# A change to a kernel

A Trainium2 kernel in raw Bass. Each change is traced through the code before it is run; then its result is given, and at the end why.

## The inputs

From the reference program:

~~~python
D_MODEL = 1024
BATCH = 1
SEQ = 1024
DEPTH = 1
D_MIX = D_MODEL
M_HEADS = 4
M_DH = 96
M_W = M_HEADS * M_DH
M_CHUNK = 64
M_CONV = 4
A_HEADS = 6
A_KV = 2
A_DH = 64
A_W = A_HEADS * A_DH
A_KVW = A_KV * A_DH
WINDOW = 128
S_HEADS = 4
S_DH = 64
S_W = S_HEADS * S_DH
S_BLOCK = 128
EPS = 1e-6
SPLITS = (M_W, M_W, M_HEADS, M_HEADS, M_W,
          A_W, A_KVW, A_KVW, A_W,
          S_W, S_W, S_W, S_W)
N_IN = int(sum(SPLITS))
OFFSETS = tuple(int(o) for o in np.cumsum(SPLITS)[:-1])
DEPTH_2 = 2
N_EVEN = (DEPTH_2 + 1) // 2
N_ODD = DEPTH_2 // 2
NSA_HEADS = 8
HEAD_DIM = 64
KV_GROUPS = 2
HEADS_PER_GROUP = NSA_HEADS // KV_GROUPS
N_BRANCH = 3
CMP_BLOCK = 32
CMP_STRIDE = 16
CMP_HIDDEN = 128
SEL_BLOCK = 64
SEL_TOPK = 8
WINDOW_2 = 512
Q_BLOCK = 128
FORCE_BONUS = 1e4
NEG = -1e30
POOL_WIDTH = D_MODEL // 2
POOL_WINDOWS = (2, 4, 8, 16)
POOL_GROUPS = len(POOL_WINDOWS)
POOL_GROUP_DIM = POOL_WIDTH // POOL_GROUPS
NSA_WIDTH = NSA_HEADS * HEAD_DIM
CONV_WIDTH = 31
def setup_inputs(seed=0):
    out = dict(first_inputs(seed))
    for name, value in second_inputs(seed + 1).items():
        if name != "x":
            out[name + "_2"] = value
    return out
def setup_inputs(seed=0):
    import zlib
    import numpy as np
    out = dict(_drawn_inputs(seed))
    spreads = {}
    factors = {'g_post': 2.948,
     'm_conv_b': 6.396,
     'm_b_i': 64.0,
     'm_norm_g': 4.623,
     'm_skip': 7.615,
     'a_sinks': 43.937,
     'cmp_pos_k_2': 29.645,
     'conv_b_pw1_2': 6.078,
     'conv_b_dw_2': 3.332,
     'conv_ln_b_2': 6.388,
     'conv_b_pw2_2': 3.951,
     'cmp_pos_v_2': 3.131}
    for name, (base, spread) in spreads.items():
        noise = np.random.default_rng([zlib.crc32(name.encode()), seed]).standard_normal(out[name].shape)
        drawn = base * np.exp(spread * noise) if base else spread * noise
        out[name] = __import__('jax').numpy.asarray(drawn.astype(out[name].dtype))
    for name, factor in factors.items():
        out[name] = (out[name] * factor).astype(out[name].dtype)
    return out
~~~

## The kernel

This version passes the check below. Parts that the changes do not touch are left out, as marked.

~~~python
import concourse.bass as bass
from concourse import mybir
from contextlib import ExitStack
F32 = mybir.dt.float32
F32R = mybir.dt.float32r
ALU = mybir.AluOpType
ACT = mybir.ActivationFunctionType
AX = mybir.AxisListType
P = 128
S = 1024
D = 1024
KC = D // P
TB = S // P
EPS = 1e-6
# ... lines 15 to 38 left out
SLOT = KC * VGW
(V_C, V_BMOD, V_GPRE, V_GPOST, V_MIX, V_FFN, V_BPW1, V_BDW, V_LNG, V_LNB, V_BPW2) = (
    0, 8, 32, 40, 48, 64, 80, 96, 104, 112, 120)
V_WDW, V_FINAL = 128, 376
V_CW, V_CB, V_NG, V_SKIP, V_PS = 384, 400, 404, 408, 412
V_POS = 416
N_COLS = 448
# ... lines 46 to 49 left out
def build(nc, x, c, w_mod, b_mod, g_pre, g_post, w_in, m_conv_w, m_conv_b, m_wq, m_wk, m_b_i, m_b_f,
# ... lines 51 to 55 left out
    with ExitStack() as ctx:
# ... lines 57 to 65 left out
        def sem(name):
            return ctx.enter_context(nc.semaphore(name))
        A_RING = 4 * KC * S
        A_SC = A_RING + 4 * 2 * SLOT
        A_SMALL = A_SC + 4 * 4 * S
        A_MAIN = A_SMALL + 4352
        A_BIG = A_MAIN + 4 * KC * S
        A_DISTS = A_BIG + 4 * FC * S
        xt = place("xt", [P, KC, S], 0)
        qt = place("qt", [P, N_H, S], 0, F32R)
        ring = place("ring", [P, 2, SLOT], A_RING)
        ring_parts = place("ring_parts", [P, 2, SLOT], A_RING, F32R)
        sc = place("sc", [P, 4, S], A_SC)
        cols = place("cols", [P, N_COLS], A_SMALL)
        ident = place("ident", [P, P], A_SMALL + 1792)
        ones = place("ones", [P, P], A_SMALL + 2304)
        stat = place("stat", [P, 16, 4], A_SMALL + 2816)
        misc = place("misc", [P, 288], A_SMALL + 3072)
        ht = place("ht", [P, KC, S], A_MAIN)
# ... lines 85 to 89 left out
        h_part = [place("h_" + part_, [P, KC, S], A_MAIN + 32768 * p_, F32R) for p_, part_ in enumerate(("high", "low"))]
        w_part = [place("w_" + part_, [P, 2, KC * GC], A_MAIN + 65536 + 16384 * p_, F32R)
                  for p_, part_ in enumerate(("high", "low"))]
        act_part = [place("act_" + part_, [P, 2, 2, S], A_MAIN + 98304 + 16384 * p_, F32R)
                    for p_, part_ in enumerate(("high", "low"))]
# ... lines 95 to 98 left out
        ps = ctx.enter_context(nc.psum_tensor("ps", [P, 4096], F32))
        def bank(b, n=1):
            return ps[:, 512 * b:512 * (b + n)]
        def part(a, shape=None, parts=P):
            n = 1
            for s_ in shape:
                n *= s_
            v = big[0:parts, a:a + n]
            if len(shape) == 2:
                return v.rearrange("p (a b) -> p a b", a=shape[0])
# ... lines 109 to 114 stand in the diff
        mz = part(9216, (M_H, S), M_D)
        cu = place("cu", [M_D, M_H, S], 0)
        mkt = place("mkt", [M_D, M_H, S], 16384)
        mk = part(5120, (TB, M_H, M_D))
        qk = part(8192, (2, M_H, M_D), M_D)
        mu = part(13312, (M_H, S + 3), M_D)
# ... lines 121 to 147 left out
        vb = part(20768, (N_G, P))
        hid = part(21024, (2, N_CMP + 1))
        hbias = part(21152, (2,))
        cdist = part(21156, (TB, N_CMP))
        force = part(21664, (TB, 16))
        imp = part(21792, (16 * 6,))
# ... lines 154 to 160 stand in the diff
        root_sum, root_col = misc[:, 272:280], misc[:, 280:288]
        w2k, w2v = misc[:, 64:192], misc[:, 192:256]
        zp = part(8192, (KC, 2, HALF))
        zc = zp[:, :, :, 0:S // 2]
        flat_sc = sc[:, :, :].rearrange("p a b -> p (a b)")
        tap_tiles = flat_sc[:, 0:3 * CONV_W * 32].rearrange("p (c t n) -> p c t n", c=3, t=CONV_W)
# ... lines 167 to 170 left out
        sum_taps = part(22144, (N_EVEN, KC))
        s = Signals()
        s.w_used = sem("w_used")
        s.par_in = sem("par_in")
        s.x_in = sem("x_in")
        s.small_in = sem("small_in")
# ... lines 177 to 186 stand in the diff
        s.rs_made = sem("rs_made")
        s.rs_wide = sem("rs_wide")
        s.sum_done = sem("sum_done")
        s.h_mul = sem("h_mul")
        s.h_hi = sem("h_hi")
        s.h_ok = sem("h_ok")
# ... lines 193 to 275 left out
        s.cmp_h2 = sem("cmp_h2")
        s.cmp_copied = sem("cmp_copied")
        s.pool_d = sem("pool_d")
        s.pool_mm = sem("pool_mm")
        s.mean_done = sem("mean_done")
# ... lines 281 to 290 stand in the diff
        T_YM = len(tiles)
        tiles += [1] * 2
        T_OUT = len(tiles)
        tiles += [1] * 2
        T_NIN = len(tiles)
        NIN_TILES = "kv_c w1 q q w1 k v u u".split()
        tiles += [{"kv_c": 1, "w1": 1, "q": 4, "k": 2, "v": 2, "u": 1}[kind] for kind in NIN_TILES]
        T_POOL = len(tiles)
        tiles += [1]
        T_MIX = len(tiles)
        tiles += [1] * KC
        T_F = []
        T_F.append(len(tiles)); tiles += [1] * G_T
        T_PW1 = len(tiles)
        tiles += [1] * 2 * KC
        T_PW2 = len(tiles)
        tiles += [1] * KC
        T_F.append(len(tiles)); tiles += [1] * G_T
        arrives = [16 * sum(tiles[t % 2:t + 1:2]) for t in range(len(tiles))]
        SPLIT = [T_MIX <= t for t in range(len(tiles))]
        def splits(t):
            return sum(SPLIT[0:t + 1])
        def freed(t):
# ... lines 314 to 319 stand in the diff
            return [ring_parts[:, t % 2, KC * P * (1 + p_):KC * P * (2 + p_)] for p_ in range(2)]
        def slot(t, parts=P):
            return ring[0:parts, t % 2, :]
        def tile_of(t, k, n):
            return slot(t)[:, 0:k * n].rearrange("p (k n) -> p k n", k=k)
# ... lines 325 to 366 left out
        def nsa_table():
            units, banks, pieces, turns, rows = [], [0] * 4, 0, 0, 0
            for o, i in enumerate(NSA_ORDER):
                for br, kind in enumerate(("cmp", "win", "sel")):
# ... lines 371 to 408 left out
        N_PAR = 21
# ... lines 410 to 433 left out
        def _(sp):
            def load(dst, src, arrived):
                sp.dma_start(dst, src).then_inc(arrived, 16)
            for half in range(2):
                load(big[:, 4096 * half:4096 * half + 4096].rearrange("p (t d) -> p t d", d=D),
# ... lines 439 to 445 stand in the diff
            load(r0[V_GPRE:V_GPRE + 8, :], g_pre[0].rearrange("(a b) -> a b", b=P), s.par_in)
            load(r0[V_GPOST:V_GPOST + 8, :], g_post[0].rearrange("(a b) -> a b", b=P), s.par_in)
            load(r0[V_MIX:V_MIX + 16, :], mix_norm_2.rearrange("l (a b) -> (l a) b", b=P), s.par_in)
            load(r0[V_FFN:V_FFN + 16, :], ffn_norm_2.rearrange("l (a b) -> (l a) b", b=P), s.par_in)
            load(r0[V_BPW1:V_BPW1 + 16, :], conv_b_pw1_2[0].rearrange("(a b) -> a b", b=P), s.par_in)
            load(r0[V_BDW:V_BDW + 8, :], conv_b_dw_2[0].rearrange("(a b) -> a b", b=P), s.par_in)
            load(r0[V_LNG:V_LNG + 8, :], conv_ln_g_2[0].rearrange("(a b) -> a b", b=P), s.par_in)
            load(r0[V_LNB:V_LNB + 8, :], conv_ln_b_2[0].rearrange("(a b) -> a b", b=P), s.par_in)
            load(r0[V_BPW2:V_BPW2 + 8, :], conv_b_pw2_2[0].rearrange("(a b) -> a b", b=P), s.par_in)
            wdw = conv_w_dw_2[0].rearrange("t (a b) -> (t a) b", b=P)
            load(r1, wdw[0:P, :], s.par_in)
            load(r2[0:120, :], wdw[P:248, :], s.par_in)
            load(r2[120:128, :], final_norm_2.rearrange("(a b) -> a b", b=P), s.par_in)
            sp.wait_ge(s.const_ok, 1)
            load(r3[0:16, 0:96], m_conv_w[0].rearrange("t (a b) -> (t a) b", b=96), s.par_in)
            load(r3[16:20, 0:96], m_conv_b[0].rearrange("(a b) -> a b", b=96), s.par_in)
            load(r3[20:24, 0:96], m_norm_g[0].rearrange("(a b) -> a b", b=96), s.par_in)
            load(r3[24:28, 0:96], m_skip[0].rearrange("(a b) -> a b", b=96), s.par_in)
            load(r3[28:32, :], pool_scale_2[0].rearrange("(a b) -> a b", b=P), s.par_in)
            for i, pos in enumerate((cmp_pos_k_2, cmp_pos_v_2)):
                load(r4[16 * i:16 * i + 16, :], pos[0].rearrange("(i two) d -> i (two d)", two=2), s.par_in)
            load(misc[0:4, 0:1], m_b_i[0].rearrange("(h o) -> h o", o=1), s.small_in)
            load(misc[0:4, 1:2], m_b_f[0].rearrange("(h o) -> h o", o=1), s.small_in)
            load(misc[:, 2:8], a_sinks[0:1, :].to_broadcast([P, A_H]), s.small_in)
            load(w2k[:, 0:64], cmp_k_w2_2[0], s.small_in)
            load(w2k[:, 64:128], cmp_k_w2_2[0], s.small_in)
            load(w2v, cmp_v_w2_2[0], s.small_in)
# ... lines 473 to 478 stand in the diff
                w, at, pairs = tile_of(t, KC, sum(n for _, n in pieces)), 0, []
                for c0, n in pieces:
# ... lines 481 to 488 stand in the diff
            sp.wait_ge(s.mod_done, 1)
            load(qk[:, 0], m_wq[0].rearrange("h d e -> d h e"), s.qk_in)
            load(qk[:, 1], m_wk[0].rearrange("h d e -> d h e"), s.qk_in)
            joined(T_AZ, win_v, ((C_AZ, A_W),))
            joined(T_SZ, win_v, ((C_SZ, S_W),))
# ... lines 494 to 499 left out
            for i in range(2):
                t = T_YM + i
                tile(t, (slot(t, M_D)[:, 0:2048].rearrange("p (k n) -> p k n", k=4),
                         w_out[0][0:M_W, 512 * i:512 * i + 512].rearrange("(k p) n -> p k n", p=M_D)))
            for i in range(2):
                t = T_OUT + i
                tile(t, (tile_of(t, 5, 512), w_out[0][M_W:D, 512 * i:512 * i + 512].rearrange("(k p) n -> p k n", p=P)))
            done = {"w1": 0, "q": 0, "u": 0}
            for at, kind in enumerate(NIN_TILES):
# ... lines 509 to 512 left out
                elif kind == "k":
                    joined(t, nin_v, ((768, 128), (1024, 128)))
                elif kind == "v":
                    joined(t, nin_v, ((896, 128), (1152, 152)))
                elif kind == "u":
                    joined(t, nin_v, ((1304 + 256 * i, 256),))
                elif kind == "q":
# ... lines 520 to 527 left out
            tile(t, (slot(t)[:, 0:512].rearrange("p (g e) -> p g e", g=4), pool_w_2[0].rearrange("g c e -> c g e")))
# ... lines 529 to 532 left out
            def ffn_tiles(l):
# ... lines 534 to 537 left out
                for m in range(2):
                    sp.wait_ge(s.g_out, (J_MIX, J_PW2)[l] + 7 + m)
                tile(t0, (tile_of(t0, KC, GC), gv[:, :, 0:GC]))
                tile(t0 + 1, (tile_of(t0 + 1, KC, GC), uv[:, :, 0:GC]))
                with nc.sync.Fori(0, (G_N - 1) // 2) as i:
                    for r in range(2):
                        for j in range(3):
                            t = t0 + 2 + 3 * r + j
                            sp.wait_ge(s.w_split, i * 6 + (W_S[l] + t - 1 - t0))
                            dst = tile_of(t, KC, GC) if j < 2 else tile_of(t, 2, D)
                            src = ((gv, uv)[j][:, :, bass.ds(i * (2 * GC) + GC * (r + 1), GC)] if j < 2
                                   else dv[:, bass.ds(i * 4 + 2 * r, 2), :])
                            load(dst, src, w_ready[t % 2])
                t = t0 + LAST
                tile(t, (tile_of(t, 2, D), dv[:, FC - 2:FC, :]))
# ... lines 553 to 555 left out
            for i in range(KC):
                for j in range(2):
                    t = T_PW1 + 2 * i + j
                    c0 = (D if j == 0 else 0) + P * i
                    tile(t, (tile_of(t, KC, P), p1_v[:, :, c0:c0 + P]))
            for i in range(KC):
                t = T_PW2 + i
                if i < 2:
                    sp.wait_ge((s.gate_out, s.up_out)[i], N_PW + KC)
                tile(t, (tile_of(t, KC, P), p2_v[:, :, P * i:P * i + P]))
            ffn_tiles(1)
            with nc.sync.Fori(0, TB // 2) as i:
                for j in range(2):
                    sp.wait_ge(s.out_ready, i * 2 + (j + 1))
                    sp.dma_start(out[0].rearrange("(t p) d -> p t d", p=P)[:, bass.ds(i * 2 + j, 1), :],
                                 sc[:, j:j + 1, :]).then_inc(out_done[j], 16)
            for j in range(2):
                sp.wait_ge(out_done[j], 16 * TB // 2)
        @block.tensor
        def _(pe):
            mm = pe.matmul
            def need(t):
                pe.wait_ge(w_ready[t % 2], arrives[t])
# ... lines 579 to 582 left out
            def feature_chunk(j, w, kk, src, m, norm=None, between=None):
                o = group(j)
                for half in range(2):
                    if half and between is not None:
                        between()
                    for k in range(kk):
                        if norm is not None and half == 0:
                            pe.wait_ge(s.h_ok, H_OK[norm] + k + 1)
                        last = mm(o[0:m, 512 * half:512 * half + 512], w(k), src(k)[:, 512 * half:512 * half + 512],
                                  start=k == 0, stop=k == kk - 1)
                last.then_inc(s.g_out, 1)
# ... lines 594 to 608 stand in the diff
                last.then_inc(s.tr_done, 1)
            def spread(n):
                pe.wait_ge(s.rs_made, n + 1)
                for t in range(TB):
                    last = mm(ps[:, 3072 + P * t:3072 + P * t + P], root_col[:, t:t + 1].to_broadcast([P, P]), ident[:, :],
                              start=True, stop=True)
                last.then_inc(s.rs_wide, 1)
            def norm_sum(n):
                pe.wait_ge(s.sq_used, 8 * n + 8)
                for t in range(TB):
                    last = mm(ps[:, 3072 + t:3073 + t], sc[:, 2, P * t:P * t + P], ones[:, 0:1], start=True, stop=True)
                last.then_inc(s.sum_done, 1)
# ... lines 621 to 631 stand in the diff
            def wide(t, n, c0, m, count, norm=None):
                w = tile_of(t, KC, n)
                for i in range(count):
                    feature_chunk(j[0], lambda k: w[:, k, c0 + m * i:c0 + m * i + m], KC, hs, m,
                                  norm if i == 0 else None)
                    j[0] += 1
            def tokens(t, n, c0, m, per, stride):
                w = tile_of(t, KC, n)
                for i in range(TB // per):
                    o = group(j[0])
                    for b in range(per):
                        for k in range(KC):
                            last = mm(o[:, stride * b:stride * b + m], ht[:, k, P * (per * i + b):P * (per * i + b) + P],
# ... lines 645 to 647 left out
            def gates_turned():
                pe.wait_ge(g_free[0], (J_IN + 4) // 2 + 1)
                for g in range(2):
                    for t in range(TB):
                        last = pe.transpose(ps[0:4, 2048 + 1024 * g + P * t:2048 + 1024 * g + P * t + P],
                                            gi[:, t, 4 * g:4 * g + 4], ident[:, :])
                last.then_inc(s.gates_up, 1)
            def rows_turned():
                pe.wait_ge(s.rows_d, 1)
                for t in range(TB):
                    pe.transpose(ps[:, 2048 + P * t:2048 + P * t + P], sc[:, 0, P * t:P * t + P], ident[:, :])
                for h in range(M_H):
                    last = mm(ps[:, 3072 + TB * h:3072 + TB * h + TB], selr[:, h, :], mrow[:, 2, :], start=True, stop=True)
                last.then_inc(s.rowcols, 1)
            def filled(n):
# ... lines 663 to 671 left out
                last = mm(bank(6 + f % 2)[0:m, :], tile_of(t, KC, width)[:, k, m * c_:m * c_ + m],
                          ht[:, k, 512 * (f % 2):512 * (f % 2) + 512], start=k == 0, stop=k == KC - 1)
# ... lines 674 to 695 left out
            for n in range(2 * M_H):
# ... lines 697 to 702 left out
                for half in range(2):
                    last = mm(ps[0:M_D, 1024 * (n % 2) + 512 * half:1024 * (n % 2) + 512 * half + 512],
# ... lines 705 to 707 left out
            for t in range(TB):
                if t >= 2:
                    pe.wait_ge(s.ktok_copied, t - 1)
                for h in range(M_H):
                    last = mm(ps[:, 2048 + 512 * (t % 2) + M_D * h:2048 + 512 * (t % 2) + M_D * h + M_D],
# ... lines 713 to 716 left out
            for t in range(TB):
                for h in range(M_H):
                    mm(ps[:, P * h:P * h + P], mkt[:, h, P * t:P * t + P], mq[:, h, P * t:P * t + P],
                       start=True, stop=True)
                for h in range(M_H):
                    last = mm(ps[:, 512 + P * h:512 + P * h + P], selr[:, h, :], sc[0:4, 1, P * t:P * t + P],
# ... lines 723 to 728 left out
                for h in range(M_H):
                    mm(ps[:, 2048 + 97 * h:2048 + 97 * h + 97], mq[:, h, P * t:P * t + P], ct[:, h, :],
                       start=True, stop=True)
                for h in range(M_H):
                    mm(ps[0:M_D, 1024 + 97 * h:1024 + 97 * h + 97], mk[:, t, h, :], mv[:, t, h, :],
# ... lines 734 to 736 left out
                for h in range(M_H):
                    last = mm(ps[:, 2560 + 97 * h:2560 + 97 * h + 97], sc[:, 3 * (t % 2), P * h:P * h + P],
# ... lines 739 to 742 left out
            for n in range(2 * M_H):
# ... lines 744 to 746 left out
                for b in range(4):
                    last = pe.transpose(ps[0:M_D, 2048 + 512 * (n % 2) + P * b:2048 + 512 * (n % 2) + P * b + P],
                                        mv[:, 4 * half + b, h, 0:M_D], ident[:, :])
# ... lines 750 to 979 left out
            def split_mm(o, part_, w, rows, start, stop):
                return mm(o, w, rows, start=start and part_ == 0, stop=stop and part_ == 2)
            def gates_and_ups(l, i, group_, norm=None):
                q = 3 * group_ - 1 if group_ else 0
                n = N_F[l] + 2 * group_
                for kind in range(2):
# ... lines 986 to 995 left out
                    for k, m, half in order:
                        if norm is not None and kind == 0 and m + half == 0:
                            pe.wait_ge(s.h_ok, H_OK[norm] + k + 1)
                        for p_, (wp_, rp_) in enumerate(PASSES):
# ... lines 1000 to 1003 left out
            def downs(l, i, group_, after):
# ... lines 1005 to 1009 left out
                for c_ in range(KC):
# ... lines 1011 to 1014 left out
                    for half in range(2):
                        for k in range(2):
                            for p_, (wp_, rp_) in enumerate(PASSES):
# ... lines 1018 to 1034 left out
            def tap_sums(c_, parity):
                n = PE_CONV[c_]
                for t in range(CONV_W):
                    plane, m = (t + parity) % 2, (t + parity) // 2
                    for i in range(4):
                        rows = slice(32 * i, 32 * i + 32)
                        j_ = t % 4
                        last = mm(bank(4 * parity + i)[32 * j_:32 * j_ + 32, :], tap_tiles[rows, c_, t, :],
                                  zp[rows, n, plane, m:m + 512], start=t < 4, stop=t >= CONV_W - 4)
                last.then_inc(s.conv_out, 1)
            def fold(c_, parity):
                pe.wait_ge(s.conv_taken, 2 * c_ + 2 - parity)
                for i in range(4):
                    last = mm(bank(4 * parity)[32 * i:32 * i + 32, :], stacked, quarter_sums[4 * parity + i],
# ... lines 1049 to 1051 left out
            for c_, n in enumerate(PE_CONV):
# ... lines 1053 to 1062 left out
            for k in range(KC):
# ... lines 1064 to 1067 left out
                for half in range(2):
                    last = mm(bank(2 + half), ones[:, :], zc[:, k, half, :], start=k == 0, stop=k == KC - 1)
# ... lines 1070 to 1080 left out
            for t in range(TB):
                if t >= 2:
                    pe.wait_ge(s.out_ready, t - 1)
                for k in range(KC):
                    last = pe.transpose(ps[:, 1024 * (t % 2) + P * k:1024 * (t % 2) + P * k + P],
                                        ht[:, k, P * t:P * t + P], ident[:, :])
                last.then_inc(s.ft_done, 1)
        @block.scalar
        def _(a):
            f = a.activation
            chained = [0]
            def chain(ins):
# ... lines 1093 to 1100 stand in the diff
                f(sc[:, k % 2, :], src[:, k, :], ACT.Square).then_inc(s.sq_ready, 1)
            def root(n, eps=EPS):
# ... lines 1103 to 1112 stand in the diff
                a.wait_ge(s.h_mul, k + 1)
                f(ht[:, k, :], ht[:, k, :], ACT.Identity, bias=misc[:, 16 + k:17 + k]).then_inc(s.h_ok, 1)
            def copy_out(j, jobs):
                for outs, m, per, stride, pieces, funcs, scale in jobs:
                    a.wait_ge(s.g_out, j + 1)
                    src = bank(2 * (j % 2), 2)[0:m, :]
                    for i, (o, func) in enumerate(zip(outs, funcs)):
# ... lines 1120 to 1129 left out
            a.dma_start(x_kept, xt[:, :, :]).then_inc(s.x_spilled, 16)
            w8 = A_D ** -0.5
            cp = lambda o, fn=ACT.Copy, sc_=1.0, m=P: ([o], m, 0, 0, None, [fn], sc_)
            def silu(h):
                a.wait_ge(s.conv_done, h + 1)
                f(cu[:, h, :], cu[:, h, :], ACT.Silu, bias=cols[0:M_D, V_CB + h:V_CB + h + 1]).then_inc(s.cu_ok, 1)
            copied = [0]
            def fill_copies(upto):
                while copied[0] < upto // 8:
# ... lines 1139 to 1141 left out
                    f(o, bank(6 + n % 2)[0:m, :], ACT.Copy).then_inc(s.fill_free, 1)
# ... lines 1143 to 1145 left out
            copy_out(J_IN + 1, [([mv[:, 2 * i:2 * i + 2, :, 0:M_D], gi[:, 2 * i:2 * i + 2, :]], P, 2, 512,
                                 [(0, M_W), (M_W, VGW)], [ACT.Copy] * 2, 1.0) for i in range(4)])
# ... lines 1148 to 1163 left out
            for n in range(2 * M_H):
                a.wait_ge(s.qk_done, n + 1)
                dst = mq[:, n, :] if n < M_H else mkt[:, n - M_H, :]
                f(dst, ps[0:M_D, 1024 * (n % 2):1024 * (n % 2) + 1024], ACT.Copy,
# ... lines 1168 to 1170 left out
            for t in range(TB):
# ... lines 1172 to 1180 left out
                f(intra, ps[:, 2560:2560 + 388], ACT.Copy).then_inc(s.mintra, 1)
# ... lines 1182 to 1184 left out
            for h in range(M_H):
                ins = f(mz[:, h, :], mz[:, h, :], ACT.Silu)
            ins.then_inc(s.mz_ok, 1)
            for h in range(M_H):
                f(cu[:, h, :], cu[:, h, :], ACT.Copy, scale=cols[0:M_D, V_SKIP + h:V_SKIP + h + 1])
# ... lines 1190 to 1193 left out
            for z, count in ((az, 3), (sz, 2)):
                for i in range(count):
                    f(z[:, i, :], z[:, i, :], ACT.Silu)
# ... lines 1197 to 1200 left out
            jobs += [([av[:, 2 * i:2 * i + 2, :], sv[:, 2 * i:2 * i + 2, :]], P, 2, 512, [(0, A_KVW), (A_KVW, A_W)],
                      [ACT.Copy] * 2, 1.0) for i in range(4)]
            assert copy_out(J_ATT, jobs) == J_OUT
            stage(a, "attention_in")
            def copy_pt(n, un):
# ... lines 1206 to 1210 left out
                f(sc[0:e, 2 + n % 2, 0:P * blocks], ps[0:e, 2048:2048 + P * blocks], ACT.Copy).then_inc(s.pt_copied, 1)
            def soft_attention(units, n0):
                N = len(units)
                for i in range(N + LAG):
                    if i < N:
# ... lines 1216 to 1219 left out
                        f(r[:, 3:4], misc[:, 2 + un.h:3 + un.h], ACT.Exp, bias=r[:, 0:1])
# ... lines 1221 to 1223 left out
                    for f_ in range(YM_AT(i) // M_H, YM_AT(i + 1) // M_H):
                        a.wait_ge(s.ym_out, f_ + 1)
                        f(ht[:, f_ // 2, 512 * (f_ % 2):512 * (f_ % 2) + 512], bank(2 + f_ % 2), ACT.Copy)\
# ... lines 1227 to 1244 left out
            f(ht[:, KC - 1, 512:1024], bank(3), ACT.Copy).then_inc(s.ym_copied, 1)
# ... lines 1246 to 1248 left out
            a.dma_start(xt[:, :, :], x_kept).then_inc(s.x_back, 16)
# ... lines 1250 to 1258 left out
            a.dma_start(x_kept, xt[:, :, :]).then_inc(s.x_spilled, 16)
            root(2)
            stage(a, "x_1")
            def queries(j, i):
# ... lines 1263 to 1266 left out
                f(qt[0:64, i, :], src[0:64, :], ACT.Copy, scale=N_D ** -0.5 / n_slope(i)).then_inc(s.q_high, 1)
                f(qt[64:128, 4 + i, :], src[64:128, :], ACT.Copy, scale=N_D ** -0.5 / n_slope(i + 4)).then_inc(s.q_high, 1)
# ... lines 1269 to 1314 left out
            def n_copies(un):
                for m, (_, blocks) in enumerate(un.pieces):
# ... lines 1317 to 1320 left out
                    f(pt[:, 512 * (p_ % 4):512 * (p_ % 4) + P * blocks],
                      ps[:, 2048 + 512 * (t % 2):2048 + 512 * (t % 2) + P * blocks], ACT.Copy).then_inc(s.n_copied, 1)
            for step in range(N_NSA + 6):
                if step < N_NSA:
                    n_exps(nsa_units[step])
                if step == N_NSA:
                    a.dma_start(xt[:, :, :], x_kept).then_inc(s.x_back, 16)
                if 0 <= step - 2 < N_NSA:
                    n_copies(nsa_units[step - 2])
                if step - 6 in nsa_last:
# ... lines 1331 to 1333 left out
                    f(no[:, :, P * NSA_ORDER[i]:P * NSA_ORDER[i] + P],
                      bank(4 + t % 2).rearrange("p (c t) -> p c t", c=4), ACT.Copy).then_inc(s.n_copied, 1)
            stage(a, "mixer_attended")
            def high(t):
                a.wait_ge(w_ready[t % 2], arrives[t])
                f(parts_of(t)[0], raw_of(t), ACT.Copy).then_inc(s.w_hi, 1)
            def norm_high(norm, k):
                a.wait_ge(s.h_mul, H_MUL[norm] + k + 1)
                f(h_part[0][:, k, :], sc[:, k % 2, :], ACT.Copy).then_inc(s.h_hi, 1)
            for k in range(4):
                f(h_part[0][:, k, :], no[:, k, :], ACT.Copy).then_inc(s.m_hi, 1)
            for g in range(4):
                a.wait_ge(s.pool_mm, g + 1)
                f(h_part[0][:, 4 + g, :], ps[:, 2048 + 1024 * (g % 2):3072 + 1024 * (g % 2)], ACT.Copy,
                  scale=cols[:, V_PS + g:V_PS + g + 1]).then_inc(s.m_hi, 1)
            a.wait_ge(s.m_ok, 8)
            stage(a, "mixer_turned")
            def product_squares(n, t0, j0):
                for k in range(KC):
# ... lines 1353 to 1357 left out
                    square(n, k, xt)
                root(n)
# ... lines 1360 to 1363 left out
            def gates(l, i, group_):
                for m in range(2):
# ... lines 1366 to 1369 left out
                    f(sc[:, m, :], bank(2 * m, 2), ACT.Silu).then_inc(s.gate_free, 1)
            def ffn(l, norm):
# ... lines 1372 to 1377 left out
                for k in range(KC):
                    a.wait_ge(s.down_free, N_DOWN[l] + 8 * (G_N - 1) + k + 1)
                    square(norm + 1, k, xt)
                root(norm + 1)
# ... lines 1382 to 1389 left out
            for n in range(KC):
# ... lines 1391 to 1394 left out
                f(sg, bank(0, 2), ACT.Sigmoid, bias=cols[:, V_BPW1 + 8 + n:V_BPW1 + 9 + n]).then_inc(s.gate_free, 1)
# ... lines 1396 to 1398 left out
            for c_, n in enumerate(PE_CONV):
                for turn, parity in enumerate((1, 0)):
# ... lines 1401 to 1403 left out
                    for i in range(4):
                        last = f(quarter_sums[4 * parity + i], bank(4 * parity + i), ACT.Copy)
                    last.then_inc(s.conv_taken, 1)
                for turn, parity in enumerate((1, 0)):
                    a.wait_ge(s.fold_out, 2 * c_ + turn + 1)
                    f(zc[:, n, parity, :], bank(4 * parity), ACT.Identity,
                      bias=cols[:, V_BDW + n:V_BDW + n + 1]).then_inc(s.zc_ok_pe, 1)
            stage(a, "convolved")
            planes = lambda row: row.rearrange("p (two m) -> p two m", two=2)
            for k in range(KC):
                a.wait_ge(s.xc_done, k + 1)
                if k >= 2:
                    a.wait_ge(s.sq_used, 8 * 5 + k - 1)
                f(planes(sc[:, k % 2, :]), zc[:, k], ACT.Square).then_inc(s.sq_ready, 1)
            high(T_PW2)
            high(T_PW2 + 1)
            root(5, LN_EPS)
            for k in range(KC):
                a.wait_ge(s.h_mul, H_MUL[5] + k + 1)
                shift, gain = cols[:, V_LNB + k:V_LNB + k + 1], cols[:, V_LNG + k:V_LNG + k + 1]
                f(planes(h_part[0][:, k, :]), zc[:, k], ACT.Silu, bias=shift, scale=gain)
                if k >= 2:
                    a.wait_ge(s.h_ok, H_OK[5] + k - 1)
                f(planes(sc[:, k % 2, :]), zc[:, k], ACT.Silu, bias=shift, scale=gain).then_inc(s.h_hi, 1)
# ... lines 1428 to 1432 left out
            for t in range(TB):
# ... lines 1434 to 1436 left out
                f(sc[:, t % 2, :], bank(2 * (t % 2), 2), ACT.Copy).then_inc(s.out_ready, 1)
        @block.vector
        def _(v):
            tt, ts, stt = v.tensor_tensor, v.tensor_scalar, v.scalar_tensor_tensor
            mul, add, sub, mx = ALU.mult, ALU.add, ALU.subtract, ALU.max
            chained = [0]
            def chain(ins):
                chained[0] += 1
                ins.then_inc(s.dve_chain, 1)
                v.wait_ge(s.dve_chain, chained[0])
# ... lines 1447 to 1453 left out
            def sum_square(n, k):
                if k == 0:
                    return
                v.wait_ge(s.sq_ready, 8 * n + k + 1)
                if k == 1:
                    tt(sc[:, 2, :], sc[:, 0, :], sc[:, 1, :], add).then_inc(s.sq_used, 2)
                else:
                    v.wait_ge(s.sq_used, 8 * n + k)
                    tt(sc[:, 2, :], sc[:, 2, :], sc[:, k % 2, :], add).then_inc(s.sq_used, 1)
            def added_and_squared(n, put):
                for k in range(KC + 1):
                    if k < KC:
# ... lines 1466 to 1501 stand in the diff
            def convolved(h):
                jm = J_IN + (h + 4 if h else 0)
                v.wait_ge(g_free[jm % 2], jm // 2 + 1)
                w = lambda t: cols[0:M_D, V_CW + 4 * t + h:V_CW + 4 * t + h + 1]
                chain(ts(cu[:, h, :], mu[:, h, 0:S], w(0), None, mul))
                for t in range(1, M_CONV):
                    ins = stt(cu[:, h, :], mu[:, h, t:t + S], w(t), cu[:, h, :], mul, add)
# ... lines 1509 to 1520 left out
            ts(hr(0), ps[0:4, 2048:3072], misc[0:4, 0:1], None, add)
            ts(hr(1), ps[0:4, 3072:4096], misc[0:4, 1:2], None, add).then_inc(s.rows_a, 1)
            v.wait_ge(s.rows_b, 1)
            chain(stt(hr(3), hr(1), 0.0, hr(2), ALU.min, sub))
# ... lines 1525 to 1545 left out
            for t in range(TB):
# ... lines 1547 to 1555 left out
                for h in range(M_H):
                    stt(ct[:, h, :], ct[:, h, :], car[0:M_D, h, t:t + 1], ps[0:M_D, 1024 + 97 * h:1121 + 97 * h], mul, add)
                v.wait_ge(s.mintra, t + 1)
                for h in range(M_H):
                    last = stt(mv[:, t, h, :], ps[:, 2048 + 97 * h:2145 + 97 * h], rc[:, t, 32 + h:33 + h],
# ... lines 1561 to 1567 left out
            chain(stt(f0, hn[:, :, M_D], -1.0, hn[:, :, M_D], mul, mx))
            chain(tt(m0, m0, rc[:, :, 64:68], mx))
            chain(v.reciprocal(f1, f0))
# ... lines 1571 to 1573 left out
            v.tensor_reduce(f2, sqs, AX.X, add).then_inc(s.ms_sum, 1)
            v.wait_ge(s.ms_root, 1)
            chain(v.reciprocal(f1, f3))
            tt(hn[:, :, 0:M_D], hn[:, :, 0:M_D], over(f1), mul).then_inc(s.ht_ready, 1)
            v.wait_ge(s.mz_ok, 1)
            for n in range(2 * M_H):
# ... lines 1580 to 1583 left out
                stt(tmp, ps[0:M_D, 2048 + 512 * (n % 2):2560 + 512 * (n % 2)], cols[0:M_D, V_NG + h:V_NG + h + 1],
# ... lines 1585 to 1594 left out
            def divided(n, un):
# ... lines 1596 to 1599 left out
                chain(v.reciprocal(r[:, 2:3], r[:, 1:2]))
                ts(row, row, r[:, 2:3], None, mul).then_inc(s.e_done, 1)
            def selection(i, g):
# ... lines 1603 to 1605 left out
                chain(v.tensor_reduce(i0, pp[:, 4:68].rearrange("p (j n) -> p j n", n=4)[:, :, 0:3], AX.X, add))
                chain(tt(i1, pp[:, 7:68:4], pp[:, 3:64:4], add))
                chain(stt(i0, i1, 0.5, i0, mul, add))
# ... lines 1609 to 1611 left out
                chain(ts(rep, rep, -2e38, NEG, ALU.is_gt, mul))
# ... lines 1613 to 1616 left out
            def soft_attention(units, n0):
                N = len(units)
                for i in range(N + LAG + 2):
                    if i < N:
# ... lines 1621 to 1625 left out
                        first = misc[:, 56 + un.h:57 + un.h]
# ... lines 1627 to 1654 left out
            def second_parts(k):
                j = J_OUT + k
                v.wait_ge(s.g_out, j + 1)
                tt(ht[:, k, :], bank(2 * (j % 2), 2), ht[:, k, :], add).then_inc(g_free[j % 2], 1)
# ... lines 1659 to 1662 left out
            def first_added(k):
                chain(stt(ht[:, k, :], ht[:, k, :], misc[:, 48 + k:49 + k], bank(6, 2), mul, mul))
                tt(xt[:, k, :], xt[:, k, :], ht[:, k, :], add).then_inc(s.x_add, 1)
# ... lines 1666 to 1781 left out
            for g in range(4):
                v.wait_ge(s.m_hi, 5 + g)
                stt(h_part[1][:, 4 + g, :], ps[:, 2048 + 1024 * (g % 2):3072 + 1024 * (g % 2)],
                    cols[:, V_PS + g:V_PS + g + 1], h_part[0][:, 4 + g, :].bitcast(F32), mul, sub).then_inc(s.m_ok, 1)
# ... lines 1786 to 1804 left out
            def split_tile(l, i, q):
                t = T_F[l] + q
                v.wait_ge(w_ready[t % 2], i * 48 + arrives[t])
# ... lines 1808 to 1823 left out
            def add_down(l, i, group_, k):
                v.wait_ge(s.down_out, i * 16 + (N_DOWN[l] - 8 + 8 * group_ + k + 1))
                v.wait_ge(s.down_free, i * 16 + (N_DOWN[l] + 8 * (group_ - 1) + k + 1))
                tt(xt[:, k, :], bank(2 * (k % 4), 2), xt[:, k, :], add).then_inc(s.down_free, 1)
# ... lines 1828 to 1837 left out
            def normed(norm, gain):
                for k in range(KC + 1):
                    if k < KC:
                        if k >= 2:
                            v.wait_ge(s.h_ok, H_OK[norm] + k - 1)
                        stt(sc[:, k % 2, :], xt[:, k, :], cols[:, gain + k:gain + k + 1], bank(6, 2), mul, mul)\
# ... lines 1844 to 1848 left out
            def ffn(l, norm, gain):
# ... lines 1850 to 1864 left out
                added_and_squared(norm + 1, lambda k: add_down(l, 0, G_N - 1, k))
                root(norm + 1)
# ... lines 1867 to 1872 left out
            pair = cols[:, V_WDW:V_WDW + 16 * N_ODD].rearrange("p (m two n) -> p m two n", two=2, n=KC)
            tt(sum_taps[:, 0:N_ODD, :], pair[:, :, 0, :], pair[:, :, 1, :], add)
            v.tensor_copy(sum_taps[:, N_ODD, :], cols[:, V_WDW + 16 * N_ODD:V_WDW + 16 * N_ODD + KC])
            chain(v.tensor_reduce(stacked, ident[:, :].rearrange("p (i b) -> p b i", i=4), AX.X, add))
            for c_, n in enumerate(PE_CONV):
                ins = tt(tap_tiles[:, c_], stacked.unsqueeze(1).to_broadcast([P, CONV_W, 32]),
                         cols[:, V_WDW + n:V_WDW + 8 * CONV_W:8].unsqueeze(2).to_broadcast([P, CONV_W, 32]), mul)
# ... lines 1880 to 1882 left out
            tap = lambda t, n: cols[:, V_WDW + 8 * t + n:V_WDW + 8 * t + n + 1]
            def gated(n):
# ... lines 1885 to 1887 left out
                stt(halves, bank(2, 2).rearrange("p (m two) -> p m two", two=2), cols[:, V_BPW1 + n:V_BPW1 + n + 1],
# ... lines 1889 to 1894 left out
            def convolve(n, steps):
# ... lines 1896 to 1898 left out
                for t in steps:
                    if t == 0:
                        chain(differences(n, later))
                        chain(ts(acc, odd[:, 0:512], sum_taps[:, 0, n:n + 1], cols[:, V_BDW + n:V_BDW + n + 1], mul, add))
                    elif t < N_EVEN:
                        chain(stt(acc, odd[:, t:t + 512], sum_taps[:, t, n:n + 1], acc, mul, add))
                    elif t == N_EVEN:
                        chain(stt(other_, later[:, 0:512], tap(1, n), acc, mul, add))
                        paired(stt(acc, even[:, 1:513], tap(2, n), acc, mul, add))
                    else:
                        m = t - N_EVEN
                        e = (m + 1) % N_EVEN
                        if m < N_ODD:
                            paired(stt(other_ if m < N_ODD - 1 else out[:, 1, :], later[:, m:m + 512], tap(2 * m + 1, n),
                                       other_, mul, add))
                        ins = stt(acc if m < N_EVEN - 1 else out[:, 0, :], even[:, e:e + 512], tap(2 * e, n), acc, mul, add)
# ... lines 1915 to 1935 left out
            added_and_squared(5, lambda k: stt(zc[:, k], planes(bank(2, 2)), -1.0 / D, zc[:, k], mul, add)
# ... lines 1937 to 1939 left out
            root(5)
# ... lines 1941 to 1948 left out
            def put_biased(k, src):
                back = xt[:, k, :].rearrange("p (m two) -> p two m", two=2)
                return stt(back, src.rearrange("p (two m) -> p two m", two=2), cols[:, V_BPW2 + k:V_BPW2 + k + 1], back,
# ... lines 1952 to 1956 left out
            scaled(xt, V_FINAL, ht)
        @block.gpsimd
        def _(g):
            chained = [0]
            def chain(ins):
                chained[0] += 1
                ins.then_inc(s.pool_chain, 1)
                g.wait_ge(s.pool_chain, chained[0])
# ... lines 1965 to 1971 stand in the diff
            dist = ht[:, 0, 0:256]
            chain(g.iota(dist, [[-1, 256]], base=P, channel_multiplier=1, allow_small_or_imprecise_dtypes=True))
            for h in range(A_H):
                o = swa_bias[:, 256 * h:256 * h + 256]
                chain(g.tensor_scalar(o, dist, -a_slope(h), 0.0, ALU.mult, ALU.add))
# ... lines 1977 to 1988 left out
            for i, un in enumerate(stick_units):
# ... lines 1990 to 2016 left out
            ta = ht[:, 0:2, :].rearrange("p a b -> p (a b)")
            tb = flat_ht[:, 1056:2096]
            chain(g.memset(ta[:, 0:16], 0.0))
            chain(g.memset(tb[:, 0:16], 0.0))
            for gi_ in range(4):
# ... lines 2022 to 2028 left out
                tw = misc[:, 256:256 + w]
# ... lines 2030 to 2042 left out
_INS = ["x", "c", "w_mod", "b_mod", "g_pre", "g_post", "w_in", "m_conv_w", "m_conv_b", "m_wq", "m_wk", "m_b_i", "m_b_f",
# ... lines 2044 to 2047 left out
_OUTS = [((1, S, D), "float32")]
def kernel(**inputs):
# ... lines 2050 to 2059 left out
    for i, (shape, dtype) in enumerate(_OUTS):
# ... lines 2061 to 2065 left out
~~~

## The check

Each version is built for the chip and then run in the instruction-level simulator with its race detector on. The run must end, and the outputs must be finite and agree with the reference within bounds. A version can fail by a data race, a semaphore race, a deadlock, NaN or inf, wrong values, a read of memory that it has not written, or a refusal by the build. The simulator fills memory that was never written with NaN and refuses most reads of bytes that still belong to an earlier tile.

## Change 1, to the kernel above

~~~diff
--- before.py
+++ after.py
@@ -109,6 +109,9 @@
             if len(shape) == 3:
                 return v.rearrange("p (a b c) -> p a b c", a=shape[0], b=shape[1])
             return v
+        flat_ht = ht[:, :, :].rearrange("p a b -> p (a b)")
+        mod_at = [ring[:, 0, 0:3 * D], ring[:, 1, 0:3 * D], flat_ht[:, 4096:4096 + 3 * D], flat_ht[:, 1024:1024 + 3 * D],
+                  ring[:, 0, 0:3 * D], ring[:, 1, 0:3 * D], flat_ht[:, 4096:4096 + 3 * D], part(3136, (3 * D,))]
         mod_sum = part(KC * D, (3 * D,))
         az = part(0, (3, S))
         sz = part(3072, (2, S))
@@ -154,7 +157,6 @@
         psum_p = part(21888, (2, 68))
         pw_rc = part(22024, (16,))
         den = part(22040, (4, 4))
-        flat_ht = ht[:, :, :].rearrange("p a b -> p (a b)")
         crow = flat_ht[:, 2112:2624].rearrange("p (g n) -> p g n", g=2)
         oacc = flat_ht[:, 2624:3648].rearrange("p (i n) -> p i n", i=2)
         pt = sc[:, 2:4, :].rearrange("p a b -> p (a b)")
@@ -177,10 +179,12 @@
         s.const_ok = sem("const_ok")
         s.stage_end = sem("stage_end")
         s.tr_done = sem("tr_done")
-        s.tr_free = sem("tr_free")
         s.cols_ok = sem("cols_ok")
         s.c_act = sem("c_act")
         s.mod_done = sem("mod_done")
+        s.par_up = sem("par_up")
+        s.mod_used = sem("mod_used")
+        s.mod_read = sem("mod_read")
         s.sq_ready = sem("sq_ready")
         s.sq_used = sem("sq_used")
         s.rs_ready = sem("rs_ready")
@@ -281,10 +285,11 @@
         s.xc_done = sem("xc_done")
         s.ft_done = sem("ft_done")
         s.out_ready = sem("out_ready")
+        mod_in = [sem("mod_in%d" % i) for i in range(5)]
         w_ready = [sem("w_ready0"), sem("w_ready1")]
         g_free = [sem("g_free0"), sem("g_free1")]
         out_done = [sem("out_done0"), sem("out_done1")]
-        tiles = [1] * 8
+        tiles = []
         T_IN = len(tiles)
         T_MVG, T_MU, T_MZ, T_AZ, T_SZ, T_AQ, T_AK, T_SQ, T_AV = range(T_IN, T_IN + 9)
         tiles += [1, 1, 1, 1, 1, 6, 2, 1, 2]
@@ -314,6 +319,8 @@
             if SPLIT[t - 2]:
                 return s.w_split, splits(t - 2)
             return s.w_used, t - 1 - splits(t - 2)
+        def mod_arrived(k):
+            return (mod_in[4], 16) if k == 7 else (mod_in[k % 4], 16 * (k // 4 + 1))
         def raw_of(t):
             return ring[:, t % 2, 0:KC * P]
         def parts_of(t):
@@ -439,7 +446,7 @@
                      x[0].rearrange("(t p) d -> p t d", p=P)[:, 4 * half:4 * half + 4, :], s.x_in)
             def rows(v, n, w=P):
                 return v.rearrange("(a b) -> a b", b=w)
-            pr = sc[:, 0:1, :].rearrange("p a b -> p (a b)")
+            pr = sc[:, 3:4, :].rearrange("p a b -> p (a b)")
             r0, r1, r2, r3, r4 = (pr[:, P * i:P * i + P] for i in range(5))
             load(r0[V_C:V_C + 8, :], c[0].rearrange("(a b) -> a b", b=P), s.par_in)
             load(r0[V_BMOD:V_BMOD + 24, :], b_mod[0].rearrange("(a b) -> a b", b=P), s.par_in)
@@ -473,6 +480,8 @@
             def tile(t, *pairs):
                 if t >= 2:
                     sp.wait_ge(*freed(t))
+                else:
+                    sp.wait_ge(*((s.mod_used, 5), (s.mod_read, 1))[t])
                 for dst, src in pairs:
                     load(dst, src, w_ready[t % 2])
             def joined(t, src, pieces):
@@ -481,8 +490,12 @@
                     pairs.append((w[:, :, at:at + n], src[:, :, c0:c0 + n]))
                     at += n
                 tile(t, *pairs)
-            for k in range(8):
-                tile(k, (slot(k)[:, 0:3 * D], w_mod[0][k * P:(k + 1) * P, :]))
+            for k in range(KC):
+                if k == 7:
+                    sp.wait_ge(s.tr_done, KC)
+                elif k >= 4:
+                    sp.wait_ge(s.mod_used, k - 3)
+                load(mod_at[k], w_mod[0][k * P:(k + 1) * P, :], mod_arrived(k)[0])
             joined(T_MVG, win_v, ((C_MVG, VGW),))
             joined(T_MU, win_v, ((C_MU, M_W),))
             joined(T_MZ, win_v, ((C_MZ, M_W),))
@@ -594,15 +607,16 @@
             def used():
                 pe.drain().then_inc(s.w_used, 1)
             pe.wait_ge(s.const_ok, 2)
-            pe.wait_ge(s.par_in, 16 * N_PAR)
-            for i, (n, o) in enumerate(((128, 0), (128, 128), (128, 256), (32, V_CW), (32, V_POS))):
-                last = pe.transpose(ps[:, o:o + n], sc[0:n, 0, P * i:P * i + P], ident[0:n, 0:n])
-            last.then_inc(s.tr_done, 1)
             pe.wait_ge(s.x_in, 32)
             for k in range(KC):
                 b = 2 + 2 * (k % 2)
                 if k >= 2:
-                    pe.wait_ge(s.tr_free, k - 1)
+                    pe.wait_ge(s.sq_ready, k - 1)
+                if k == 3:
+                    pe.wait_ge(s.par_in, 16 * N_PAR)
+                    for i, (n, o) in enumerate(((128, 0), (128, 128), (128, 256), (32, V_CW), (32, V_POS))):
+                        last = pe.transpose(ps[:, o:o + n], sc[0:n, 3, P * i:P * i + P], ident[0:n, 0:n])
+                    last.then_inc(s.par_up, 1)
                 for t in range(TB):
                     last = pe.transpose(ps[:, 512 * b + P * t:512 * b + P * t + P],
                                         big[:, D * t + P * k:D * t + P * k + P], ident[:, :])
@@ -621,11 +635,15 @@
                 if n:
                     spread(n)
             norm_sum(0)
-            pe.wait_ge(s.w_used, KC)
+            pe.wait_ge(s.mod_used, 5)
             for n in range(24):
-                last = mm(ps[:, 512 + n:513 + n], mod_sum[:, P * n:P * n + P], ones[:, 0:1], start=True, stop=True)
-            last.then_inc(s.mod_done, 1)
-            spread(0)
+                mm(ps[:, 512 + n:513 + n], mod_sum[:, P * n:P * n + P], ones[:, 0:1], start=True, stop=False)
+            for k in range(5, KC):
+                pe.wait_ge(*mod_arrived(k))
+                for n in range(24):
+                    last = mm(ps[:, 512 + n:513 + n], mod_at[k][:, P * n:P * n + P], misc[:, 8 + k:9 + k],
+                              start=False, stop=k == KC - 1)
+                last.then_inc((s.mod_read, s.mod_done)[k == KC - 1], 1)
             stage(pe, "loaded")
             hs = lambda k: ht[:, k, :]
             j = [J_IN]
@@ -1093,8 +1111,6 @@
                 chained[0] += 1
                 ins.then_inc(s.act_chain, 1)
                 a.wait_ge(s.act_chain, chained[0])
-            a.wait_ge(s.cols_ok, 1)
-            f(misc[:, 8:16], cols[:, V_C:V_C + 8], ACT.Silu).then_inc(s.c_act, 1)
             def square(n, k, src):
                 if 8 * n + k >= 2:
                     a.wait_ge(s.sq_used, 8 * n + k - 1)
@@ -1103,10 +1119,15 @@
                 a.wait_ge(s.sum_done, n + 1)
                 f(root_sum, ps[:, 3072:3072 + TB], ACT.Sqrt, bias=eps, scale=1.0 / D).then_inc(s.rs_ready, 1)
             for k in range(KC):
-                a.wait_ge(s.tr_free, k + 1)
-                if k == 0:
-                    a.wait_ge(s.tr_done, 1)
-                square(0, k, xt)
+                b = 2 + 2 * (k % 2)
+                a.wait_ge(s.tr_done, k + 1)
+                f(xt[:, k, :], bank(b, 2), ACT.Copy)
+                if k >= 2:
+                    a.wait_ge(s.sq_used, k - 1)
+                f(sc[:, k % 2, :], bank(b, 2), ACT.Square).then_inc(s.sq_ready, 1)
+                if k == 3:
+                    a.wait_ge(s.cols_ok, 1)
+                    f(misc[:, 8:16], cols[:, V_C:V_C + 8], ACT.Silu).then_inc(s.c_act, 1)
             root(0)
             stage(a, "loaded")
             for k in range(KC):
@@ -1466,36 +1487,38 @@
                         put(k)
                     if k >= 1:
                         sum_square(n, k - 1)
-            v.wait_ge(s.tr_done, 1)
+            def root(n):
+                v.wait_ge(s.rs_ready, n + 1)
+                v.reciprocal(root_col, root_sum).then_inc(s.rs_made, 1)
+                v.wait_ge(s.rs_wide, n + 1)
+            v.wait_ge(s.par_up, 1)
             v.tensor_copy(cols[:, :], ps[:, 0:N_COLS]).then_inc(s.cols_ok, 1)
-            def turned(k):
-                v.wait_ge(s.tr_done, k + 2)
-                v.tensor_copy(xt[:, k, :], bank(2 + 2 * (k % 2), 2)).then_inc(s.tr_free, 1)
-            added_and_squared(0, turned)
+            def weighed(k):
+                v.wait_ge(*mod_arrived(k))
+                if k == 0:
+                    v.wait_ge(s.c_act, 1)
+                    ts(mod_sum, mod_at[k], misc[:, 8:9], None, mul).then_inc(s.mod_used, 1)
+                else:
+                    v.wait_ge(s.mod_used, k)
+                    stt(mod_sum, mod_at[k], misc[:, 8 + k:9 + k], mod_sum, mul, add).then_inc(s.mod_used, 1)
+            for k in range(KC):
+                sum_square(0, k)
+                if k in (3, 5):
+                    weighed(k // 2 - 1)
+            weighed(2)
+            root(0)
+            weighed(3)
+            weighed(4)
             v.wait_ge(s.cols_ok, 1)
             v.wait_ge(s.small_in, 96)
-            v.wait_ge(s.c_act, 1)
-            for k in range(KC):
-                v.wait_ge(w_ready[k % 2], arrives[k])
-                w = slot(k)[:, 0:3 * D]
-                if k == 0:
-                    ts(mod_sum, w, misc[:, 8:9], None, mul).then_inc(s.w_used, 1)
-                else:
-                    v.wait_ge(s.w_used, k)
-                    stt(mod_sum, w, misc[:, 8 + k:9 + k], mod_sum, mul, add).then_inc(s.w_used, 1)
             v.tensor_scalar(misc[:, 56:62], misc[:, 2:8], -1.0, None, mul)
             v.wait_ge(s.mod_done, 1)
             chain(tt(misc[:, 16:40], ps[:, 512:536], cols[:, V_BMOD:V_BMOD + 24], add))
             stt(misc[:, 40:48], misc[:, 24:32], 1.0, cols[:, V_GPRE:V_GPRE + 8], add, mul)
             tt(misc[:, 48:56], misc[:, 32:40], cols[:, V_GPOST:V_GPOST + 8], mul)
-            def root(n):
-                v.wait_ge(s.rs_ready, n + 1)
-                v.reciprocal(root_col, root_sum).then_inc(s.rs_made, 1)
-                v.wait_ge(s.rs_wide, n + 1)
             def scaled(src, g0, dst, gains=cols, made=s.h_ok):
                 for k in range(KC):
                     stt(dst[:, k, :], src[:, k, :], gains[:, g0 + k:g0 + k + 1], bank(6, 2), mul, mul).then_inc(made, 1)
-            root(0)
             stage(v, "loaded")
             scaled(xt, 40, ht, misc, s.h_mul)
             v.wait_ge(s.x_spilled, 16)
@@ -1965,7 +1988,7 @@
             def select(o, pattern, op, fill, base, mult):
                 return g.affine_select(out=o, in_=o, pattern=pattern, compare_op=op, fill=fill, base=base,
                                        channel_multiplier=mult)
-            g.memset(sc[:, 0, 384:512], 0.0).then_inc(s.const_ok, 1)
+            g.memset(sc[:, 3, 384:512], 0.0).then_inc(s.const_ok, 1)
             g.memset(ones[:, :], 1.0)
             chain(g.memset(ident[:, :], 0.0))
             select(ident[:, :], [[-1, P]], ALU.not_equal, 1.0, 0, 1).then_inc(s.const_ok, 1)
~~~

### Trace

1. The hunks, in order.
 - `flat_ht` moves up; new `mod_at`, eight 3072-wide views on `ring`, `ht` and `big`.
 - The old `flat_ht` line goes.
 - `tr_free` goes; `par_up`, `mod_used`, `mod_read` come.
 - `mod_in[0..4]` are added; `tiles` starts empty, so `T_IN` is 0.
 - `mod_arrived(k)` is added.
 - The parameter rows `pr` go from `sc` plane 0 to plane 3.
 - `tile(t)` for t = 0, 1 waits on `mod_used` 5 and `mod_read` 1.
 - The SP loads of `w_mod` go to `mod_at`.
 - PE: parameter transposes move inside the x loop at k = 3; the bank wait becomes `sq_ready`.
 - PE: modulation columns in bank 1 become an accumulation over `mod_sum` and chunks 5..7; the `w_used` wait and `spread(0)` go.
 - ACT: the opening Silu moves to k = 3; ACT copies banks 2-5 to `xt` and squares them.
 - DVE: `root` moves up; five `weighed` calls are interleaved; `root(0)` runs before `weighed(3)`.
 - GpSimd: the zero fill goes to `sc` plane 3.

2. Memory of `mod_at`. `ring[:, 0, 0:3*D]` and `ring[:, 1, 0:3*D]` are the ranges the old `slot(k)[:, 0:3*D]` used. Views 2 and 6 are `flat_ht` 4096..7168, view 3 is 1024..4096, disjoint. The printed GpSimd scratch `dist = ht[:, 0, 0:256]` is 0..256, disjoint from both. View 7 is `big` 3136..6208, inside the raw x at 0..8192; `mod_sum` is 8192..11264. Does the load of view 7 overwrite raw x too early? `sp.wait_ge(s.tr_done, KC)` needs 8, and `tr_done` now rises only once per k, so all eight chunks have been transposed. Closed. Further early writers of `big` in GpSimd's left-out lines cannot be judged.

3. Reuse and counts of the loads. k = 4 waits `mod_used` 1 (ring 0 read), k = 5 waits 2 (ring 1), k = 6 waits 3 (view 2 read). `mod_arrived` gives mod_in[0] 16 then 32, likewise 1 and 2, mod_in[3] 16 and mod_in[4] 16. The second load on each shared semaphore is issued after the first was consumed, so increments cannot mix. Ring tile 0 waits `mod_used` 5 (chunk 4 read) and tile 1 waits `mod_read` 1 (chunk 5 read by PE). Both match.

4. Parameter rows. GpSimd zeroes `sc[:, 3, 384:512]`, which is `r3`; SP waits `const_ok` 1 before loading there; PE reads `sc[0:n, 3, ...]`. Squares use planes 0 and 1, the sum plane 2. Names and bytes agree.

5. The x loop by hand.
 - PE k = 0 fills banks 2-3, k = 1 banks 4-5. k = 2 waits `sq_ready` 1; ACT's Copy and Square of k = 0 precede it in ACT's FIFO, and the increment is on the second reader.
 - ACT k = 2 waits `sq_used` 1. DVE first waits `par_up`. PE k = 3 waits `sq_ready` 2, which ACT reaches with k = 0, 1; then `par_in`, the five transposes to bank 0, `par_up` 1. DVE copies `cols`, then `sum_square(0, 1)` needs `sq_ready` 2 and raises `sq_used` to 2. No cycle.
 - DVE k = 3: `sq_ready` 4, then `weighed(0)` waits `c_act`, which ACT gives after its own k = 3 and `cols_ok` 1. `mod_used` = 1.
 - k = 5: `weighed(5 // 2 - 1)` is `weighed(1)`, `mod_used` = 2.
 - k = 7: `sq_used` is 2 + 6 = 8. Then `weighed(2)`, `mod_used` = 3.

6. The norm statistic. PE `norm_sum(0)` waits `sq_used` 8, writes bank 6 and raises `sum_done` to 1. ACT `root(0)` waits `sum_done` 1 and raises `rs_ready` to 1. DVE `root(0)` waits `rs_ready` 1, writes `root_col`, raises `rs_made` to 1, then executes `v.wait_ge(s.rs_wide, n + 1)`, that is `rs_wide` >= 1.

7. Who raises `rs_wide`? In the printed code only `spread`: `last.then_inc(s.rs_wide, 1)`. `spread(n)` is reached from `norm_sum` through `if n:` / `spread(n)`, the last two lines of its body, kept as context. With n = 0 the condition is false. Before the change the separate line `spread(0)` after the modulation matmuls supplied the first increment; the diff deletes it. Could another call lie in an unseen line here? The def of `spread`, the def of `norm_sum` and the hunk run without a gap from line 609 to 631, so after `norm_sum(0)` comes directly `pe.wait_ge(s.mod_used, 5)`.

8. Could PE get past that wait and reach a later `norm_sum(n)` with n > 0? `mod_used` stands at 3. Increments 4 and 5 come from `weighed(3)` and `weighed(4)`, printed after `root(0)` on DVE. DVE is held at `rs_wide` 1. PE waits for DVE at `mod_used` 5, DVE waits for PE at `rs_wide` 1. SP also stops: after loading chunk 7 it goes to tile 0 and waits `mod_used` 5. ACT has passed `root(0)` and is held in `stage`; the `h_mul` 1 that it needs after that DVE gives only later. Nothing else printed raises either semaphore. The cycle is independent of timing.

9. Remaining place, the bank 1 accumulation. `for n in range(24)` issues `start=True, stop=False` on columns 512..535, all in bank 1. The Trainium skill (PSUM page) says that a first_mm matmul clears the written bits of the whole 2 KiB bank over the quadrants it writes. After n = 23 only column 535 keeps its bit. The pass for k = 5 with `start=False` then overwrites columns 512..534, discarding the share of chunks 0..4; k = 6 and 7 add onto chunk 5. Only column 23 gets the full sum. On a chip this would give wrong modulation values, but it sits behind the wait on `mod_used` 5, so execution never gets there.

10. Would a race appear before the hang? PSUM: bank 0 is written by PE and read by DVE after `par_up`; banks 2-5 are handed over by `tr_done` and `sq_ready`; bank 6 by `sum_done`. `sc` planes 0 and 1 are rewritten after `sq_used` k - 1: at k = 2 the value 2 comes from the instruction that read both planes. At k = 4 the wait is for 3, given by the sum that read plane 0 at k = 2. Nothing unordered is found.

11. Ranking. Met first, on every schedule, is the mutual wait of DVE on `rs_wide` 1 and PE on `mod_used` 5, caused by the vanished `spread(0)` beside an unchanged `if n:`. The lost partial sums in bank 1 come second and stay hidden. The forecast is a deadlock in the opening phase.

Verdict before the run: it deadlocks (chance of passing: 2 in 100).

### Result

The version deadlocked.

~~~text
DeadlockException: Deadlock detected!
simulate(): machine quiescent with 40 timeline(s) still parked — deadlock:
  Core 0: DVE waits for PE, PE waits for DVE.
  The program has branches, so an instruction said to be still to come may never run.
  Core 0: DVE is stuck at I-12468 (EventSemaphore, just before kernel.py:1503): rs_wide (Sem117) is 0 and must be >= 1. PE I-2536 (Matmult, kernel.py:627) would add 1, but comes 1686 instructions afte
~~~

## Trying a fix

Steps 7 and 8 found it: DVE lacks `rs_wide` 1 because `if n:` skips `spread(0)`. PE I-2536 at line 627 is the matmul of a later `spread`, behind PE's wait for `mod_used` 5. Step 9's clearing of bank 1 is mended too.

~~~diff
--- before.py
+++ after.py
@@ -633,10 +633,9 @@
                     last = mm(ps[:, 3072 + t:3073 + t], sc[:, 2, P * t:P * t + P], ones[:, 0:1], start=True, stop=True)
                 last.then_inc(s.sum_done, 1)
-                if n:
-                    spread(n)
+                spread(n)
             norm_sum(0)
             pe.wait_ge(s.mod_used, 5)
             for n in range(24):
-                mm(ps[:, 512 + n:513 + n], mod_sum[:, P * n:P * n + P], ones[:, 0:1], start=True, stop=False)
+                mm(ps[:, 512 + n:513 + n], mod_sum[:, P * n:P * n + P], ones[:, 0:1], start=n == 0, stop=False)
             for k in range(5, KC):
                 pe.wait_ge(*mod_arrived(k))
~~~

`spread(0)` now needs only `rs_made` 1, which DVE gives before its `rs_wide` wait, so `weighed(3)` and `weighed(4)` can follow. Only column 512 clears bank 1; the other 23 columns overwrite cleared bits once, and chunks 5 to 7 add. Remaining risks are early writers of `ht` or `big` in left-out lines, left-out waits on `tr_done`, and how the simulator treats groups without their own start. Chance of passing: 82 in 100.

The patched version stopped with an error in the simulator.

~~~text
RuntimeError: I-581: start=False matmul into ps outside an open accumulation group in that PSUM bank (none started, already stopped, or the data belongs to another group): missing start=True?
~~~

### A second try, on top of the first

The first cause was right, but the patch fell short in bank 1. PE issues no start=False matmul before these sums, and they stand behind `mod_used` 5, so DVE passed `rs_wide` 1. I-581 is then one of these `start=False` matmuls, outside an open group: a single start, at n = 0, serves all 24 columns, while the pass for k = 7 puts a stop on each of them. Twenty-four starts without a stop would lose the partial sums of step 9, since each start clears the bank. Change 1 caused both by spreading one column's sum over separate passes. The repair opens, fills and closes each column's group before the next start: `mod_sum`, then chunks 5, 6 and 7. Cleared bits leave finished columns' data alone. `mod_read` and `mod_done` must rise only in the last column, n = 23, when every column of a chunk has been read.

~~~diff
--- before.py
+++ after.py
@@ -636,12 +636,13 @@
             norm_sum(0)
             pe.wait_ge(s.mod_used, 5)
-            for n in range(24):
-                mm(ps[:, 512 + n:513 + n], mod_sum[:, P * n:P * n + P], ones[:, 0:1], start=n == 0, stop=False)
             for k in range(5, KC):
                 pe.wait_ge(*mod_arrived(k))
-                for n in range(24):
+            for n in range(24):
+                mm(ps[:, 512 + n:513 + n], mod_sum[:, P * n:P * n + P], ones[:, 0:1], start=True, stop=False)
+                for k in range(5, KC):
                     last = mm(ps[:, 512 + n:513 + n], mod_at[k][:, P * n:P * n + P], misc[:, 8 + k:9 + k],
                               start=False, stop=k == KC - 1)
-                last.then_inc((s.mod_read, s.mod_done)[k == KC - 1], 1)
+                    if n == 23:
+                        last.then_inc((s.mod_read, s.mod_done)[k == KC - 1], 1)
             stage(pe, "loaded")
             hs = lambda k: ht[:, k, :]
~~~

Each column now has one start and one stop with nothing between, so no start meets an open sum. SP issues chunks 5 to 7 before tile 0 and tile 1, so waiting for all three closes no cycle. `mod_read` still rises twice, the second time after the counted one, and `mod_done` once. What remains is a left-out early use of `ht` or `big`, or an unseen wait on `tr_done`. Chance of passing: 86 in 100.

The patched version passed the check.

The run confirms the two mends together; neither was tested alone, and the patched version was not run on a chip. Both faults are cured: `spread(0)` is back, and each column's sum is whole. Given up is part of the overlap: no column sum starts before chunks 5 to 7 have arrived, and tile 1, which waits for `mod_read`, is now held for chunk 7 too. A `spread(0)` call directly after `norm_sum(0)` would serve as well as the dropped `if n:`.

## Why change 1 failed

The rule for the deadlock comes from the code: each of two waits has its only reachable increment behind the other. Before the change, the unconditional `spread(0)` after the modulation matmuls made up for the `if n:` in `norm_sum`. A chip would be harmed as well: the debugging page of the Trainium skill names unsatisfiable semaphore waits as a cause of kernel hangs.

The second fault has its own rule. By the PSUM page of the Trainium skill, a start clears the written bits of its whole bank over the quadrants it writes, and no data. A sum that is still open there loses its share at its next matmul, while a finished one keeps its value. Before the change each column was one matmul with `start=True, stop=True`, so nothing was open when the next one started.

By that page, a single start for all 24 disjoint columns is also sound, since the others find their bits clear and overwrite. The simulator asked for more of the first try: its message shows that it refused one of its `start=False` matmuls as outside an open group, in sums that had one start but a stop on every column in the pass for k = 7. Closing one column before opening the next meets both rules.

The trace in hindsight. The forecast was right. Steps 6 to 8 decided it. Step 7 leaned on a contiguous stretch of printed code, and the message bears it out by placing PE's next increment 1686 instructions on. The doubt in step 2 about left-out GpSimd writers of `big` is not settled by the deadlock; the patched version keeps `mod_at`, and its run reported no fault there. Step 9's loss of partial sums in bank 1 was never run as written, since the first try altered that line along with the guard. That try got past the deadlock and stopped at a group error in the same sums, so the bank 1 accumulation did lie hidden behind the deadlock, as step 9 said.

To carry over. When a change deletes a standalone call that served the first trip and leaves a guard such as `if n:` on the shared one, check who now gives the first semaphore increment, and whether the producer stands behind a wait that its own consumer must satisfy. Then read on past the deadlock: where columns of one PSUM bank become sums over several matmuls, no sum may be open in the quadrants where a later start clears the bank's bits. Closing each sum before the next one starts ensures that, and it satisfied this simulator too.
